# A change to a kernel

A Trainium2 kernel in Tile. Each change is traced through the code before it is run; then its result is given, and at the end why.

## The inputs

From the reference program:

~~~python
D_MODEL = 1024
BATCH = 1
SEQ = 256
DEPTH = 1
N_MEM = 256
HEAD_DIM = 64
FOX_HEADS = D_MODEL // HEAD_DIM
FOX_W = FOX_HEADS * HEAD_DIM
SB_HEADS = D_MODEL // HEAD_DIM
SB_W = SB_HEADS * HEAD_DIM
LRU_W = D_MODEL
LRU_BLOCKS = D_MODEL // HEAD_DIM
LRU_BW = LRU_W // LRU_BLOCKS
LRU_CONV = 4
LRU_C = 8.0
MEM_HEADS = 4
MEM_HD = D_MODEL // MEM_HEADS
MEM_W = MEM_HEADS * MEM_HD
N_BRANCH = 4
BRANCH_W = D_MODEL
D_FF = ((8 * D_MODEL // 3 + 255) // 256) * 256
FFN_CONV = 3
Q_BLOCK = 128
EPS = 1e-6
N_IN = 3 * FOX_W + FOX_HEADS + 2 * LRU_W + 3 * SB_W + MEM_W + N_BRANCH * D_MODEL
DEPTH_2 = 2
GRID_W = 64
CTX_LEN = 256
N_HEADS = 8
N_KV_HEADS = 2
HEAD_DIM_2 = 128
Q_PER_KV = N_HEADS // N_KV_HEADS
ROPE_THETA = 10000.0
GLA_HEADS = 4
GLA_DK = D_MODEL // 2 // GLA_HEADS
GLA_DV = D_MODEL // GLA_HEADS
GLA_RANK = 16
GLA_TAU = 16.0
GLA_CHUNK = 64
CONV_CH = D_MODEL
CONV_WIDTH = 31
D_FF_2 = -(-8 * D_MODEL // (3 * 256)) * 256
ALPHA = (2.0 * DEPTH_2) ** 0.25
def setup_inputs(seed=0):
    out = dict(first_inputs(seed))
    for name, value in second_inputs(seed + 1).items():
        if name != "x":
            out[name + "_2"] = value
    return out
def setup_inputs(seed=0):
    import zlib
    import numpy as np
    out = dict(_drawn_inputs(seed))
    spreads = {}
    factors = {'attn_norm_g': 6.676,
     'mem_norm_g': 8.0,
     'fox_q_norm_g': 8.0,
     'fox_k_norm_g': 8.0,
     'lru_conv_b': 5.65,
     'lru_b_a': 8.0,
     'lru_b_x': 8.0,
     'mem_q_norm_g': 8.0,
     'mem_k_norm_g': 8.0,
     'b_gate': 8.0,
     'ffn_norm_g': 4.93,
     'ffn_conv_b': 8.0,
     'ctx_2': 8.0,
     'c_ctx_2': 8.0,
     'b_ada_2': 6.706,
     'q_norm_2': 8.0,
     'k_norm_2': 8.0,
     'w_att_o_2': 7.4,
     'gla_w_a2_2': 8.0,
     'gla_b_a_2': 8.0,
     'gla_norm_2': 8.0,
     'conv_b_dw_2': 8.0,
     'conv_ln_g_2': 8.0,
     'conv_ln_b_2': 8.0}
    for name, (base, spread) in spreads.items():
        noise = np.random.default_rng([zlib.crc32(name.encode()), seed]).standard_normal(out[name].shape)
        drawn = base * np.exp(spread * noise) if base else spread * noise
        out[name] = jnp.asarray(drawn.astype(out[name].dtype))
    for name, factor in factors.items():
        out[name] = (out[name] * factor).astype(out[name].dtype)
    return out
~~~

## The kernel

This version passes the check below. Parts that the changes do not touch are left out, as marked.

~~~python
import math
from contextlib import ExitStack, contextmanager
from itertools import chain
import numpy as np
import concourse.bass as bass
import concourse.tile as tile
from concourse import mybir
F32 = mybir.dt.float32
F32R = mybir.dt.float32r
I32 = mybir.dt.int32
U8 = mybir.dt.uint8
AF = mybir.ActivationFunctionType
ALU = mybir.AluOpType
AX = mybir.AxisListType
P = 128
D = 1024
T = 256
KT = 8
FT = 22
EPS = 1e-6
ALPHA = 4.0 ** 0.25
# ... lines 22 to 24 left out
for _n, _w in (("foxq", D), ("foxk", D), ("foxv", D), ("foxf", 16), ("lrux", D), ("lrug", D),
               ("sbq", D), ("sbk", D), ("sbv", D), ("memq", D), ("gates", 4 * D)):
    C1[_n] = (_o, _o + _w)
    _o += _w
C2 = {}
_o = 0
for _n, _w in (("k", 256), ("v", 256), ("kg", 512), ("vg", D), ("glr", 32), ("q", D), ("qg", 512),
# ... lines 32 to 39 stand in the diff
         ("foxq", "F", 8), ("foxk", "F", 8), ("foxv", "V", 8),
         ("sbq", "F", 8), ("sbk", "F", 8), ("sbv", "V", 8), ("memq", "F", 8)]
    p += [(f"gb{n}", "F", 16) for n in range(4)]
    p += [("out", "F", 8), ("gu", "F", 2 * FT), ("dn", "D", 24)]
    for l in range(2):
# ... lines 45 to 51 stand in the diff
        o += n
    return pos, o
POS, NUNITS = _plan()
PV = {}
_o = 0
for _n, _w in (("attn_g", 8), ("mem_g", 8), ("bf", 1), ("fqg", 2), ("fkg", 2), ("lcw", 32), ("lcb", 8), ("lba", 8),
               ("lbx", 8), ("lam", 8), ("mqg", 2), ("mkg", 2), ("bgate", 32), ("ffn_g", 8), ("fcw", 66), ("fcb", 22),
               *[(f"{n}{l}", w) for l in range(2) for n, w in (
                   ("qn", 1), ("kn", 1), ("gn", 2), ("dw", 248), ("dwb", 8), ("clg", 8), ("clb", 8),
                   ("l1g", 8), ("l1b", 8), ("l2g", 8), ("l2b", 8), ("bada", 48))],
               ("c", 16)):
    PV[_n] = (_o, _o + _w)
    _o += _w
# ... lines 65 to 71 stand in the diff
CB = {}
_o = 0
for _n, _w in (("b64", P), ("nT", P), ("nones", P), ("cmask", T), ("smask", P), ("samask", P)):
    CB[_n] = (_o, _o + _w)
    _o += _w
NCB = _o
def _consts():
    c = np.zeros((P, NCC), np.float32)
    c1 = np.zeros((P, NCB), np.float32)
    i = np.arange(P)
    def put(n, v):
        d, t = (c, CC) if n in CC else (c1, CB)
        d[:, t[n][0]:t[n][1]] = v
    put("ident", np.eye(P))
# ... lines 86 to 92 stand in the diff
    put("smask", (i[:, None] < i[None]).astype(np.float32))
    put("samask", np.where(i[:, None] < i[None], 0.0, -BIG))
    t = np.arange(T)
    inv = 10000.0 ** (-np.arange(0, 64, 2, dtype=np.float32) / np.float32(64))
    inv = inv.astype(np.float32)
    ang = np.concatenate([(t // 64).astype(np.float32)[:, None] * inv, (t % 64).astype(np.float32)[:, None] * inv], -1)
    co, si = np.cos(ang).T, np.sin(ang).T
    put("cosx", np.concatenate([co, co], 0))
    put("sinx", np.concatenate([-si, si], 0))
    g = np.zeros((P, len(LEVELS), P), np.float32)
    for n, s in enumerate(LEVELS):
# ... lines 104 to 108 left out
def _pack(x):
    ws = np.zeros((NUNITS, P, 1024), np.float32)
    def f(m):
        return m.reshape(KT, P, m.shape[1] // P, P).transpose(2, 1, 0, 3)
    def putf(name, m):
        u = f(m)
        ws[POS[name]:POS[name] + len(u)] = u.reshape(len(u), P, 1024)
    def putpair(name, a, b):
        u = np.stack([f(a), f(b)], 1)
        u = u.reshape(-1, P, 1024)
        ws[POS[name]:POS[name] + len(u)] = u
    def putv(name, m):
# ... lines 121 to 137 stand in the diff
    putv("memv", wk[:, D:])
    for n in ("lrux", "lrug", "foxq", "foxk", "sbq", "sbk", "memq"):
        putf(n, w[:, slice(*C1[n])])
    for n in ("foxv", "sbv"):
        putv(n, w[:, slice(*C1[n])])
    g = w[:, slice(*C1["gates"])]
    for n in range(4):
        putpair(f"gb{n}", g[:, n * D:(n + 1) * D], x["w_branch"][0, n])
# ... lines 146 to 152 stand in the diff
        def col(n):
            return w[:, slice(*C2[n])]
        def per_head(m):
            return m.reshape(D, -1, P)[:, :, order].reshape(D, -1)
# ... lines 157 to 161 left out
        putv(f"vg{l}", col("vg"))
        gl = np.zeros((D, P), np.float32)
# ... lines 164 to 166 left out
        glu = col("glu")
        putpair(f"glu{l}", glu[:, D:], glu[:, :D])
        ga = col("gates")
        for n, o in enumerate(("w_att_o_2", "w_gla_o_2", "w_conv_o_2")):
# ... lines 171 to 177 stand in the diff
        v = v.reshape(-1, P).T
        a, b = PV[n]
        pv[:, a:a + v.shape[1]] = v
    vec("attn_g", x["attn_norm_g"][0])
    vec("mem_g", x["mem_norm_g"][0])
    pv[:16, PV["bf"][0]] = x["b_forget"][0]
    for n, k in (("fqg", "fox_q_norm_g"), ("fkg", "fox_k_norm_g")):
        pv[:64, PV[n][0]] = x[k][0]
        pv[64:, PV[n][0] + 1] = x[k][0]
# ... lines 187 to 210 left out
    cc = np.stack([x["c_2"][0].reshape(KT, P), x["c_ctx_2"].reshape(KT, P)], -1)
    pv[:, PV["c"][0]:PV["c"][1]] = cc.transpose(1, 0, 2).reshape(P, 16)
    wl = np.zeros((P, 2, KT, P), np.float32)
# ... lines 214 to 217 left out
    wff = x["w_in"][0][:, slice(*C1["foxf"])].reshape(KT, P, 16).transpose(1, 0, 2)
# ... lines 219 to 225 left out
    tok = np.stack([fm(x["x"][0]), fm(x["mem"][0]), fm(x["ctx_2"][0])])
# ... lines 227 to 231 left out
def run(*gens):
    for g in gens:
        for _ in g:
            pass
def step(g, n):
    for _ in range(n):
        if next(g, g) is g:
            return False
    return True
def weave(*parts):
    live = list(parts)
    while live:
        live = [(g, n) for g, n in live if step(g, n)]
# ... lines 245 to 255 left out
class Builder:
    AHEAD = 2
    def __init__(self, tc, a, ctx, order=None):
        self.tc, self.nc, self.a, self.ctx = tc, tc.nc, a, ctx
        self.n_lo = 0
        self.lo_pool = (3, 5)
        self.order, self.asked, self.ready = order, [], []
        self.n_ready = 0
# ... lines 264 to 269 stand in the diff
        self.stp = ep(name="stp", bufs=1, space=bass.MemoryType.PSUM)
    def act(self, out, in_, f=AF.Copy, **k):
        return self.nc.scalar.activation(out, in_, f, **k)
    def tt(self, out, a, b, op, eng=None):
        return (eng or self.nc.vector).tensor_tensor(out=out, in0=a, in1=b, op=op)
    def stt(self, out, a, s, b, op0, op1):
        return self.nc.vector.scalar_tensor_tensor(out=out, in0=a, scalar=s, in1=b, op0=op0, op1=op1)
# ... lines 277 to 279 left out
    def mm(self, out, l, r, start=True, stop=True, **k):
# ... lines 281 to 290 left out
    def cst(self, n):
        if n in CC:
            return self.cc[:, slice(*CC[n])]
        return self.cb[:, slice(*CB[n])]
    @contextmanager
    def pool(self, name, side=None):
        kw = {} if side is None else {"side": side}
        with self.tc.tile_pool(name=name, bufs=1, reuse_waits="tile", **kw) as p:
            yield p
    @contextmanager
    def phase(self, name, t1=6, t2=6, t4=0):
        old = getattr(self, "tmp", None)
        with self.pool(name) as p:
            self.tmp = (p, {"t1": t1, "t2": t2, "t4": t4})
            yield p
        self.tmp = old
    def t(self, name, w=T, rows=P):
        p, bufs = self.tmp
        tag = "t1" if w <= T else "t2" if w <= 512 else "t4"
        return p.tile([rows, w], F32, tag=tag, name=name, bufs=bufs[tag])
# ... lines 311 to 316 left out
    def split(self, src, hi, lo, eng=None):
        self.act(hi, src)
        self.tt(lo, src, hi.bitcast(F32), ALU.subtract, eng or self.lo_eng())
# ... lines 320 to 322 left out
    def unit(self, idx, n=1024):
        if self.order is None:
            self.asked.append((idx, n))
            return Null(), Null()
        assert self.order[len(self.asked)] == (idx, n)
        self.asked.append((idx, n))
        while self.n_ready < min(len(self.asked) + self.AHEAD, len(self.order)):
            self.ready.append(self.load(*self.order[self.n_ready]))
            self.n_ready += 1
        return self.ready.pop(0)
    def load(self, idx, n):
        raw = self.wp.tile([P, 1024], F32, tag="raw", name="raw", bufs=3)
# ... lines 335 to 340 left out
    def mm3(self, o, w, x, nk, xk, first=True, last=True):
        hi, lo = w
        xh, xl = x
        c = lambda t, k: t[:, k * P:(k + 1) * P]
        for k in range(nk):
            self.mm(o, c(hi, k), xh(xk + k), start=first and k == 0, stop=False)
        for k in range(nk):
            self.mm(o, c(hi, k), xl(xk + k), start=False, stop=False)
        for k in range(nk):
            self.mm(o, c(lo, k), xh(xk + k), start=False, stop=last and k == nk - 1)
    def pair(self, name, i, h, n=2):
        hh, hl = h
        ps = self.mmp.tile([P, 512], F32, tag="mm", name="mm")
# ... lines 354 to 357 left out
    def proj_pair(self, name, ft, ha, hb, N):
        out = []
        ps = None
        for j, (hh, hl) in enumerate((ha, hb)):
            if N == 512 or j == 0:
                ps = self.mmp.tile([P, 512], F32, tag="mm", name="mm")
            o = ps[:, :N] if N == 512 else ps[:, j * N:(j + 1) * N]
            w = self.unit(POS[name] + 2 * ft + j)
            self.mm3(o, w, (lambda k, hh=hh: hh[:, k], lambda k, hl=hl: hl[:, k]), KT, 0)
            out.append(o)
        return out
    def tok(self, name, c, h):
        hh, hl = h
        w = [self.unit(POS[name] + 2 * c + j) for j in range(2)]
        ps = self.mmp.tile([P, 512], F32, tag="mm", name="mm")
        for t in range(2):
            n = 0
            for x, part in ((hh, 0), (hl, 0), (hh, 1)):
                for k in range(KT):
                    wk = w[k // 4][part][:, (k % 4) * T:(k % 4 + 1) * T]
                    self.mm(ps[:, t * T:(t + 1) * T], x[:, k, t * P:(t + 1) * P], wk, start=n == 0, stop=n == 23)
                    n += 1
        return ps.rearrange("p (t c) -> p t c", t=2)
    def rsqrt(self, ps, w, n):
        v, r, t = self.t("nv", w), self.t("nr", w), self.t("nt", w)
        self.ts(v, ps, 1.0 / n, EPS, ALU.mult, ALU.add)
        self.ts(r.bitcast(I32), v.bitcast(I32), -0.5, float(0x5F377000), ALU.mult, ALU.add)
        for c in (1.5009, 1.5000006):
            self.tt(t, r, r, ALU.mult)
            self.stt(t, t, -0.5, v, ALU.mult, ALU.mult)
# ... lines 388 to 394 stand in the diff
        ps = self.st()[:, :T]
        self.mm(ps, self.ones(), s)
        return ps
    def total_sq(self, x):
        ps = self.st()[:, :T]
        for f in range(0, KT, 4):
# ... lines 401 to 403 left out
            self.tt(a, a, b, ALU.add)
            for j in range(2):
                self.mm(ps, self.ones(), a[:, j * T:(j + 1) * T], start=f + j == 0, stop=f + j == 5)
        return ps
    def rms_h(self, x, g, hh, hl):
        r = self.rsqrt(self.total_sq(x), T, D)
        for f in range(KT):
            t = self.t("ht")
            self.stt(t, x[:, f], self.pvc(g, f), r, ALU.mult, ALU.mult)
            self.split(t, hh[:, f], hl[:, f])
# ... lines 414 to 417 left out
    def modulate(self, x, xc, sc, sh, hh, hl):
        r = self.ln_core(x, xc)
        for f in range(KT):
            t = self.t("ht")
            self.stt(t, xc[:, f], sc[:, f:f + 1], r, ALU.mult, ALU.mult)
            self.act(hh[:, f], t, AF.Identity, bias=sh[:, f:f + 1])
            self.stt(hl[:, f], t, sh[:, f:f + 1], hh[:, f].bitcast(F32), ALU.add, ALU.subtract)
    def post(self, z, g, b):
        r = self.ln_core(z, z)
        for f in range(KT):
            t = self.t("ht")
            self.stt(t, z[:, f], self.pvc(g, f), r, ALU.mult, ALU.mult)
            self.act(z[:, f], t, AF.Identity, bias=self.pvc(b, f))
    def attend(self, q, segs, vt, nd, evac):
        nk = len(segs) * T
        nkt = nk // P
        prs = []
        for qt in range(2):
# ... lines 436 to 444 left out
            self.ts(pr[:, :nk], pr[:, :nk], rs, None, ALU.mult)
            prs.append(pr)
        pts = []
        for i in range(0, nkt, 2):
            ps = self.ps("pt")
            for kt in range(i, i + 2):
                for qt in range(2):
                    o = (kt - i) * T + qt * P
                    self.nc.tensor.transpose(ps[:, o:o + P], prs[qt][:, kt * P:(kt + 1) * P], self.cst("ident"))
            pt = self.t("ptsb", 512)
            (self.act if i == 0 else self.nc.vector.tensor_copy)(pt, ps)
            pts.append(pt)
        ov = self.ps("av")
        for d in range(nd):
            for kt in range(nkt):
# ... lines 460 to 498 stand in the diff
            weave((fox, 2), (self.branch(1, h, yl, acc, False), 1))
            ys = newy()
            stick = self.stick(h, ys, bp)
            step(stick, 3)
            bf = self.branch(0, h, yf, acc, False)
            weave((stick, 3), (bf, 1))
            run(bf)
            run(self.branch(2, h, ys, acc, False))
            mx = newy()
# ... lines 508 to 518 stand in the diff
                self.act(gp[:, 2:], pg)
                c = self.t("cv")
                w = lambda i: self.pvc("fcw", i * FT + ft)
                self.ts(c, gp[:, 0:T], w(0), self.pvc("fcb", ft), ALU.mult, ALU.add)
                self.stt(c, gp[:, 1:1 + T], w(1), c, ALU.mult, ALU.add)
# ... lines 524 to 530 stand in the diff
        for f in range(KT):
            self.act(mx[0][:, f], acc[:, f], scale=0.5)
            self.stt(mx[1][:, f], acc[:, f], 0.5, mx[0][:, f].bitcast(F32), ALU.mult, ALU.subtract)
    def gated(self, name, ft, h, y, acc, first, bias):
        pg, py = self.proj_pair(name, ft, h, y, T)
        t = self.t("gt")
        self.act(t, pg, AF.Tanh, bias=bias, scale=0.5)
        if first:
            self.stt(acc[:, ft], t, 1.0, py, ALU.add, ALU.mult)
        else:
            self.stt(t, t, 1.0, py, ALU.add, ALU.mult)
            self.tt(acc[:, ft], acc[:, ft], t, ALU.add, self.nc.gpsimd)
    def branch(self, n, h, y, acc, first):
        for ft in range(KT):
            self.gated(f"gb{n}", ft, h, y, acc, first, self.hbg[:, n * 8 + ft:n * 8 + ft + 1])
            yield
    def mem_kv(self, mh, mk, mv):
        for f in range(0, KT, 2):
            self.mem_norm(self.pair("memk", f, mh), mk[:, f:f + 2], self.pvs("mkg"))
            yield
            self.act(mv[:, :, f * P:f * P + T], self.tok("memv", f // 2, mh))
            yield
    def mem(self, h, mk, mv, y):
        for f in range(0, KT, 2):
            mq = self.t("mq", 512).rearrange("p (f n) -> p f n", n=T)
            self.mem_norm(self.pair("memq", f, h), mq, self.mqg)
            self.attend([mq[:, 0], mq[:, 1]], [[mk[:, f], mk[:, f + 1]]],
                        lambda kt, d: mv[:, kt, (f + d) * P:(f + d + 1) * P], 2,
                        lambda ov: [self.psplit(ov[:, d * T:(d + 1) * T], y[0][:, f + d], y[1][:, f + d])
                                    for d in range(2)])
            yield
    def mem_norm(self, ps, out, g):
        raw, sq = self.t("hraw", 512), self.t("hsq", 512)
# ... lines 564 to 571 left out
    def lru(self, h, y, bp):
        nc = self.nc
        for f in range(0, KT, 2):
            ps = self.pair("lrux", f, h)
            xc = bp.tile([P, 2, T], F32, tag="xc", name="xc", bufs=2)
# ... lines 577 to 598 left out
    def lru_tile(self, f, xc, ga, y):
        nc = self.nc
        ps = self.ps("lr")
# ... lines 602 to 608 left out
        self.act(av, nl, AF.Exp, scale=-1.0)
# ... lines 610 to 613 left out
        self.tt(ix, ix, th, ALU.mult)
        nc.vector.tensor_tensor_scan(out=th, data0=av, data1=ix, initial=0.0, op0=ALU.mult, op1=ALU.add)
        self.stt(th, th, 0.25, ga, ALU.mult, ALU.mult)
        self.split(th, y[0][:, f], y[1][:, f])
    def fox(self, h, y, bp):
        nc = self.nc
        ps = self.st()
        wf = self.wff
        n = 0
        for x, w in ((h[0], wf[0]), (h[1], wf[0]), (h[0], wf[1])):
            for k in range(KT):
                self.mm(ps[:16, :T], w[:, k * 16:(k + 1) * 16], x[:, k], start=n == 0, stop=n == 23)
                n += 1
        z, e = self.t("fz", rows=16), self.t("fe", rows=16)
        ncf = bp.tile([16, T], F32, tag="ncf", name="ncf")
        self.act(z, ps[:16, :T], AF.Identity, bias=self.pvc("bf")[:16])
# ... lines 630 to 636 stand in the diff
        def norm(ps, tag, g):
            raw, sq = self.t("hraw", 512), self.t("hsq", 512)
            self.act(raw, ps)
            self.act(sq, ps, AF.Square)
            st = self.st()
            self.mm(st, self.cst("b64"), sq)
            r = self.rsqrt(st, 512, 64)
            out = [bp.tile([P, 2, T], F32, tag=f"{tag}{i}", name=f"{tag}{i}", bufs=2) for i in range(2)]
            for i in range(2):
                self.stt(flat(out[i]), raw, g[:, i:i + 1], r, ALU.mult, ALU.mult)
            return out
        spare = (64, 0)
        for f in range(0, KT, 2):
            qz = norm(self.pair("foxq", f, h), "qz", self.fqg)
            for i, row in enumerate(spare):
# ... lines 652 to 682 left out
                nc.tensor.transpose(pt[:, o:o + P], s[:, c:c + P], self.cst("ident"))
# ... lines 684 to 688 left out
        self.act(out, out, AF.Exp, scale=-1.0)
# ... lines 690 to 718 left out
    def stick_head(self, q, k):
# ... lines 720 to 722 left out
        self.mm(z[:, :T], k[:, :P], q)
        self.mm(z[:, T:384], k[:, P:], q[:, P:], start=False, skip_group_check=True)
        e = self.t("se", 384)
        self.softplus_abs(e, z[:, :384])
        self.stt(e, z[:, :384], 0.0, e, ALU.max, ALU.add)
        self.tt(dg(e), dg(e), self.cst("smask").unsqueeze(1).to_broadcast([P, 2, P]), ALU.mult, nc.gpsimd)
        kw = dict(start=False, stop=True, skip_group_check=True)
        self.mm(z[:, :T], self.cst("nT"), e[:, :T], **kw)
        self.mm(z[:, P:T], self.cst("nones"), e[:, T:384], **kw)
        self.mm(z[:, T:384], self.cst("nT"), e[:, T:384], **kw)
        w = self.t("sw", 384)
        self.tt(dg(w), dg(z[:, :384]), self.cst("samask").unsqueeze(1).to_broadcast([P, 2, P]), ALU.add)
# ... lines 735 to 768 stand in the diff
    def ada_steps(self, l, out):
        nc = self.nc
        for g in range(6):
            ps = self.adp.tile([P, 512], F32, tag="ad", name="ad")
            for k in range(KT):
                raw = self.wp.tile([P, 1024], F32, tag="raw", name="wada", bufs=3)
                nc.sync.dma_start(raw, self.a["wa"][l * 48 + g * KT + k])
                for j in range(4):
                    self.mm(ps[j * 32:(j + 1) * 32, :T], self.sc[:, k], raw[:, j * T:(j + 1) * T], start=k == 0,
                            stop=k == KT - 1)
                if k < KT - 1:
                    yield
            s = self.cp.tile([P, T], F32, tag="adas", name="adas")
            self.act(s, ps[:, :T])
            pt = ps[:, T:]
            for b in range(2):
                nc.tensor.transpose(pt[:, b * P:(b + 1) * P], s[:, b * P:(b + 1) * P], self.cst("ident"))
            for v in range(2):
                src = pt.rearrange("p (b j c) -> p j b c", b=2, j=4)[:, :, :, v]
                o = PV[f"bada{l}"][0] + g * 8
                self.tt(out[v][:, g * 8:(g + 1) * 8].rearrange("p (j b) -> p j b", b=2), src,
                        self.pv[:, o:o + 8].rearrange("p (j b) -> p j b", b=2), ALU.add)
# ... lines 791 to 793 left out
            yield
    def qk_norm(self, ps, out, g):
        raw, sq = self.t("hraw", 512), self.t("hsq", 512)
# ... lines 797 to 809 left out
    def gla_in(self, l, h, bp, with_q):
# ... lines 811 to 813 left out
        vg = [None, None]
# ... lines 815 to 822 left out
        def pair(hp):
# ... lines 824 to 829 left out
            vg[hp] = bp.tile([P, 2, 512], F32, tag="vg", name="vg", bufs=2)
# ... lines 831 to 834 left out
    def kv_in(self, l, h, bp, tag=""):
# ... lines 836 to 838 left out
        self.act(vt, self.tok(f"v{l}", 0, h))
        return kt, vt
    def gates_cum(self, glr, hp):
        nc = self.nc
        cum = self.t("cum", 1024).rearrange("p (d h n) -> p d h n", d=2, h=2)
        for d in range(2):
            ps = self.ps("gz")
            for i in range(2):
                hd = 2 * hp + i
                self.mm(ps[:, i * T:(i + 1) * T], self.w2[:, d, hd * P:(hd + 1) * P], glr)
            e = self.t("ge", 512)
            self.softplus_abs(e, ps)
            self.stt(e, ps, 0.0, e, ALU.min, ALU.subtract)
            for i in range(2):
# ... lines 853 to 859 stand in the diff
        nc = self.nc
        cum = self.gates_cum(glr, hp)
        yield
        if new_S is not None:
            self.gla_state(hp, qk, vg, cum, new_S)
            yield
        qkp = qk[:, 2 * hp:2 * hp + 2]
# ... lines 867 to 869 left out
        for li, sz in enumerate(LEVELS):
            nb = T // (2 * sz)
            F = self.t("gF", 1024).rearrange("p (h w n) -> p h w n", h=2, w=2)
            for i in range(2):
                v = lambda t: t.rearrange("p (b two s) -> p b two s", two=2, s=sz)
                B, C, FQ, FK = v(cum[:, 0, i]), v(cum[:, 1, i]), v(F[:, i, 0]), v(F[:, i, 1])
# ... lines 876 to 896 left out
        ps = self.ps("ga").rearrange("p (h b n) -> p h b n", h=2, n=P)
# ... lines 898 to 933 left out
    def gla_state(self, hp, qk, vg, cum, S):
# ... lines 935 to 938 left out
        self.act(w, w, AF.Exp, scale=1.0 / 16.0)
        for d in range(2):
            self.tt(w[:, d], w[:, d], qk[:, 2 * hp:2 * hp + 2, 1], ALU.mult)
        for i in range(2):
            hd = 2 * hp + i
            pt = self.ps("gt")
            for d in range(2):
                for jt in range(2):
                    c = (2 * d + jt) * P
                    nc.tensor.transpose(pt[:, c:c + P], w[:, d, i, jt * P:(jt + 1) * P], self.cst("ident"))
            kt = self.t("gkt", 512)
            self.act(kt, pt)
            ps = self.ps("gs").rearrange("p (d n) -> p d n", d=2)
            for d in range(2):
                for jt in range(2):
                    c = (2 * d + jt) * P
# ... lines 955 to 965 stand in the diff
                     for c in "hl")
    def ctx_memory(self, l, h, bp, keep):
        qk, vg, glr, gates, pairs = self.gla_in(l, h, bp, False)
        S = keep.tile([P, 2, 4, T], F32, tag="ct", name="S")
        run(gates, pairs[0])
        cum = self.gates_cum(glr, 0)
        self.gla_state(0, qk, vg, cum, S)
        run(pairs[1])
        cum = self.gates_cum(glr, 1)
        self.gla_state(1, qk, vg, cum, S)
        kt, vt = self.kv_in(l, h, keep)
        return kt, vt, S
    def attention(self, l, h, y, kt, vt, mem, bp):
        nd = 1
        for f in range(0, KT, 2):
            q = bp.tile([P, 2, T], F32, tag="q", name="q", bufs=2)
# ... lines 982 to 993 left out
        for ft, yp in enumerate(yps):
# ... lines 995 to 1002 left out
    def glu(self, l, h, yps):
        nc = self.nc
        for ft, yp in enumerate(yps):
            pg, pa = self.proj_pair(f"glu{l}", ft, h, h, T)
            t = self.t("gt")
            self.act(t, pg, AF.Tanh, scale=0.5)
            nc.gpsimd.memset(yp[:, :15], 0.0)
            nc.gpsimd.memset(yp[:, 15 + T:], 0.0)
            self.stt(yp[:, 15:15 + T], t, 1.0, pa, ALU.add, ALU.mult)
            yield
    def mix(self, l, h, x, ada, mem, bp, keep, then=None):
        nc = self.nc
        self.act(x, x, scale=ALPHA)
        qk, vg, glr, gates, pairs = self.gla_in(l, h, bp, True)
        S = mem[2] if mem else None
        new_S = None if mem else keep.tile([P, 2, 4, T], F32, tag="S", name="S")
        gla = [self.gla_pair(l, hp, qk, vg, glr, S, new_S) for hp in range(2)]
        run(gates)
        kt, vt = self.kv_in(l, h, bp if mem else keep, "x" if mem else "")
        if mem:
            self.rope(kt)
# ... lines 1024 to 1031 stand in the diff
                yield
        att = self.attention(l, h, ya, kt, vt, mem, bp)
        conv = self.conv(l, yps, ca)
        side = chain(pairs[0], self.glu(l, h, yps), pairs[1])
        step(att, 1)
        for i in range(16):
            step(att, 1)
            step(side, 1)
            if i >= 4:
                step(gla[0], 1)
# ... lines 1042 to 1047 stand in the diff
            step(g0, 1)
            step(conv, 2)
        run(gla[1], g0)
        yg = newy()
        for f in range(0, KT, 2):
# ... lines 1053 to 1055 left out
            for j in range(2):
                sj = s[:, j * T:(j + 1) * T]
                self.tt(sj, sj, qk[:, f // 2, j], ALU.mult, nc.gpsimd)
                self.split(sj, yg[0][:, f + j], yg[1][:, f + j])
            step(conv, 2)
        g1 = gated(1, yg)
        step(g1, 3)
        run(conv)
        yc = newy()
        r = self.ln_core(ca, ca)
        for f in range(KT):
            t = self.t("ht")
            self.stt(t, ca[:, f], self.pvc(f"clg{l}", f), r, ALU.mult, ALU.mult)
            self.act(t, t, AF.Silu, bias=self.pvc(f"clb{l}", f))
            self.split(t, yc[0][:, f], yc[1][:, f])
        run(g1, gated(2, yc))
# ... lines 1072 to 1074 left out
        self.halve(acc, mx)
        for f in range(0, KT, 2):
            ps = self.pair(f"out{l}", f, mx)
            for j in range(2):
                self.stt(x[:, f + j], ps[:, j * T:(j + 1) * T], ada[:, 16 + f + j:17 + f + j], x[:, f + j],
# ... lines 1080 to 1119 stand in the diff
            self.ts(t, self.pvs(n), 0.5, None, ALU.mult)
        self.spl, e = c("spl", 8), c("spe", 8)
        self.softplus_abs(e, self.pvs("lam"))
        self.ts(self.spl, self.pvs("lam"), 0.0, None, ALU.min)
        self.tt(self.spl, e, self.spl, ALU.subtract)
        self.ts(self.spl, self.spl, 4.0, None, ALU.mult)
        self.fqg = c("fqgs", 2)
        self.ts(self.fqg, self.pvs("fqg"), 0.125, None, ALU.mult)
        self.mqg = c("mqgs", 2)
        self.ts(self.mqg, self.pvs("mqg"), 1.0 / 16.0, None, ALU.mult)
        self.qns = c("qns", 2)
        for l in range(2):
            self.ts(self.qns[:, l:l + 1], self.pvc(f"qn{l}"), P ** -0.5, None, ALU.mult)
        self.hm = c("hm", 2)
        nc.gpsimd.memset(self.hm, 0.0)
        nc.gpsimd.memset(self.hm[:64, 0:1], 0.125)
        nc.gpsimd.memset(self.hm[64:, 1:2], 0.125)
        for l in range(2):
            self.ts(self.pvs(f"dw{l}"), self.pvs(f"dw{l}"), 0.5, None, ALU.mult)
        self.sc = cp.tile([P, KT, 32], F32, tag="sc", name="sc")
        nc.gpsimd.memset(self.sc, 0.0)
        self.act(self.sc[:, :, 0:2], self.pvs("c").rearrange("p (k v) -> p k v", v=2), AF.Silu)
class Tiles:
    def __init__(self, t):
        self.t = t
    def __getitem__(self, i):
        return self.t[i[1]][(i[0],) + i[2:]]
def program(tc, a, out, stage, order):
    nc = tc.nc
    with ExitStack() as ctx:
        b = Builder(tc, a, ctx, order)
# ... lines 1151 to 1184 stand in the diff
def build(tc, a, out, stage="all"):
    order = program(Null(), Null(), Null(), stage, None)
    program(tc, a, out, stage, order)
def kernel(**inputs):
    import concourse.bacc as _bacc
    from concourse.bass_utils import run_bass_kernel_spmd as _run
# ... lines 1191 to 1200 left out
~~~

## The check

Each version is built for the chip and then run in the instruction-level simulator with its race detector on. The run must end, and the outputs must be finite and agree with the reference within bounds. A version can fail by a data race, a semaphore race, a deadlock, NaN or inf, wrong values, a read of memory that it has not written, or a refusal by the build. The simulator fills memory that was never written with NaN and refuses most reads of bytes that still belong to an earlier tile. Tile gives a tile its slot at its first write; tiles of one tag take their slots in the order in which the code first writes them, while other ready work may be reordered; a deadlock over slots is found when the kernel is built.

## Change 1, to the kernel above

~~~diff
--- before.py
+++ after.py
@@ -32,8 +32,7 @@
                ("r", D), ("glu", 2 * D), ("gates", 3 * D)):
     C2[_n] = (_o, _o + _w)
     _o += _w
-HALVES = ((6, 5), (6, 5))
-WHOLE = ((8, 8, 6),)
+CHUNKS = (8, 8, 6)
 LEVELS = (128, 64, 32, 16, 8, 4, 2, 1)
 def _plan():
     p = [("memk", "F", 8), ("memv", "V", 8), ("lrux", "F", 8), ("lrug", "F", 8),
@@ -45,7 +44,7 @@
         p += [(f"k{l}", "F", 2), (f"v{l}", "V", 2), (f"kg{l}", "F", 4), (f"vg{l}", "V", 8), (f"glr{l}", "F", 1),
               (f"q{l}", "F", 8), (f"qg{l}", "F", 4), (f"r{l}", "F", 8), (f"glu{l}", "F", 16)]
         p += [(f"gb{n}_{l}", "F", 16) for n in range(3)]
-        p += [(f"out{l}", "F", 8), (f"gu{l}", "F", 2 * FT), (f"dn{l}", "D", 32 if l == 0 else 24)]
+        p += [(f"out{l}", "F", 8), (f"gu{l}", "F", 2 * FT), (f"dn{l}", "D", 24)]
     pos, o = {}, 0
     for name, _, n in p:
         pos[name] = o
@@ -65,7 +64,7 @@
 NPV = _o
 CC = {}
 _o = 0
-for _n, _w in (("ident", P), ("ones", T), ("cosx", T), ("sinx", T)):
+for _n, _w in (("ident", P), ("cosx", T), ("sinx", T)):
     CC[_n] = (_o, _o + _w)
     _o += _w
 NCC = _o
@@ -86,7 +85,6 @@
     put("b64", i[:, None] // 64 == i[None] // 64)
     put("nT", -(i[:, None] >= i[None]).astype(np.float32))
     put("nones", -1.0)
-    put("ones", 1.0)
     m = np.zeros((P, T), np.float32)
     m[:, P:] = np.where(i[None] <= i[:, None], 0.0, -BIG)
     put("cmask", m)
@@ -121,17 +119,15 @@
         n = m.shape[1] // T
         u = m.reshape(2, 4, P, n, T).transpose(3, 0, 2, 1, 4).reshape(2 * n, P, 1024)
         ws[POS[name]:POS[name] + len(u)] = u
-    def putd(name, m, sets):
-        o, k0 = POS[name], 0
-        for chunks in sets:
-            for ft in range(KT):
-                k = k0
-                for n in chunks:
-                    blk = m[k * P:(k + n) * P, ft * P:(ft + 1) * P]
-                    ws[o, :, :n * P] = blk.reshape(n, P, P).transpose(1, 0, 2).reshape(P, n * P)
-                    k += n
-                    o += 1
-            k0 += sum(chunks)
+    def putd(name, m):
+        o = POS[name]
+        for ft in range(KT):
+            k = 0
+            for n in CHUNKS:
+                blk = m[k * P:(k + n) * P, ft * P:(ft + 1) * P]
+                ws[o, :, :n * P] = blk.reshape(n, P, P).transpose(1, 0, 2).reshape(P, n * P)
+                k += n
+                o += 1
     w = x["w_in"][0]
     wk = x["w_mem_kv"][0]
     putf("memk", wk[:, :D])
@@ -146,7 +142,7 @@
     putf("out", x["w_out"][0])
     up = x["w_up"][0]
     putpair("gu", up[:, :FT * P], up[:, FT * P:])
-    putd("dn", x["w_down"][0], WHOLE)
+    putd("dn", x["w_down"][0])
     order = np.concatenate([np.arange(0, P, 2), np.arange(1, P, 2)])
     for l in range(2):
         w = x["w_in_2"][l]
@@ -171,7 +167,7 @@
             putpair(f"gb{n}_{l}", ga[:, n * D:(n + 1) * D], x[o][l])
         putf(f"out{l}", x["w_out_2"][l])
         putpair(f"gu{l}", x["w_ff_gate_2"][l], x["w_ff_up_2"][l])
-        putd(f"dn{l}", x["w_ff_down_2"][l], HALVES if l == 0 else WHOLE)
+        putd(f"dn{l}", x["w_ff_down_2"][l])
     wa = x["w_ada_2"].reshape(2, KT, P, 6, 1024).transpose(0, 3, 1, 2, 4).reshape(96, P, 1024)
     pv = np.zeros((P, NPV), np.float32)
     def vec(n, v):
@@ -264,6 +260,12 @@
         ep = lambda **k: ctx.enter_context(tc.tile_pool(**k))
         self.cp = ep(name="cp", bufs=1)
         self.wp = ep(name="wp", bufs=3)
+        cp = self.cp
+        self.cc = cp.tile([P, NCC], F32, tag="cc", name="cc")
+        self.pv = cp.tile([P, NPV], F32, tag="pv", name="pv")
+        self.gm = cp.tile([P, len(LEVELS), P], U8, tag="gm", name="gm")
+        self.ones_t = cp.tile([P, T], F32, tag="ones", name="ones")
+        self.nc.gpsimd.memset(self.ones_t, 1.0)
         self.mmp = ep(name="mmp", bufs=3, space=bass.MemoryType.PSUM)
         self.adp = ep(name="adp", bufs=1, space=bass.MemoryType.PSUM)
         self.atp = ep(name="atp", bufs=3, space=bass.MemoryType.PSUM)
@@ -388,7 +390,7 @@
             self.stt(r, t, c, r, ALU.add, ALU.mult)
         return r
     def ones(self):
-        return self.cst("ones")[:, :P]
+        return self.ones_t[:, :P]
     def total(self, x):
         s = self.t("fsum")
         self.nc.vector.tensor_reduce(out=s, in_=x.rearrange("p f n -> p n f"), axis=AX.X, op=ALU.add)
@@ -460,39 +462,51 @@
                 self.mm(ov[:, d * T:(d + 1) * T], vt(kt, d), pts[kt // 2][:, kt % 2 * T:kt % 2 * T + T], start=kt == 0,
                         stop=kt == nkt - 1)
         evac(ov)
-    def block1(self, xt, fill):
+    def block1(self, xt, ct, fill):
         nc = self.nc
         with self.pool("b1") as bp, self.phase("b1t", t1=7, t2=7):
-            hh = bp.tile([P, KT, T], F32R, tag="hh", name="hh")
-            hl = bp.tile([P, KT, T], F32R, tag="hl", name="hl")
-            h = (hh, hl)
             def newy():
                 return tuple(Tiles([bp.tile([P, T], F32R, tag="y" + c, name="y" + c, bufs=16) for _ in range(KT)])
                              for c in "hl")
-            self.cb = bp.tile([P, NCB], F32, tag="cb", name="cb")
             memt = bp.tile([P, KT, T], F32, tag="acc", name="memt")
-            nc.sync.dma_start(memt, self.a["tok"][1])
+            for i in range(0, KT, 2):
+                nc.sync.dma_start(memt[:, i:i + 2], self.a["tok"][1, :, i:i + 2])
+            nc.sync.dma_start(self.pv, self.a["pv"])
             mh = newy()
             self.rms_h(memt, "mem_g", *mh)
-            self.rms_h(xt, "attn_g", hh, hl)
+            mk = bp.tile([P, KT, T], F32, tag="mk", name="mk")
+            mv = bp.tile([P, 2, D], F32, tag="mv", name="mv")
+            kv = self.mem_kv(mh, mk, mv)
+            step(kv, 1)
+            nc.sync.dma_start(xt, self.a["tok"][0])
+            h = self.new_h()
+            self.rms_h(xt, "attn_g", *h)
+            self.setup()
+            self.cb = bp.tile([P, NCB], F32, tag="cb", name="cb")
+            nc.sync.dma_start(self.cb, self.a["cst1"])
             wr = self.t("wfr", P)
-            nc.scalar.dma_start(self.cb, self.a["cst1"])
-            nc.scalar.dma_start(wr, self.a["wff"].rearrange("p k c -> p (k c)"))
+            nc.sync.dma_start(wr, self.a["wff"].rearrange("p k c -> p (k c)"))
             self.wff = [bp.tile([P, P], F32R, tag=f"wff{q}", name=f"wff{q}") for q in "hl"]
             self.split(wr, *self.wff, eng=nc.vector)
-            mk = bp.tile([P, KT, T], F32, tag="mk", name="mk")
-            mv = bp.tile([P, 2, D], F32, tag="mv", name="mv")
-            run(self.mem_kv(mh, mk, mv))
+            run(kv)
+            nc.sync.dma_start(ct, self.a["tok"][2])
             acc = bp.tile([P, KT, T], F32, tag="acc", name="acc")
             ym = newy()
-            mem = self.mem(h, mk, mv, ym)
-            run(mem)
+            run(self.mem(h, mk, mv, ym))
             self.wl = bp.tile([P, 2, KT, P], F32, tag="mk", name="wl")
-            nc.scalar.dma_start(self.wl, self.a["wl"])
+            nc.sync.dma_start(self.wl, self.a["wl"])
+            gf = bp.tile([P, len(LEVELS), P], F32, tag="mv", name="gf")
+            nc.sync.dma_start(gf, self.a["gm"])
+            nc.vector.tensor_copy(self.gm, gf)
             yl = newy()
             lru = self.lru(h, yl, bp)
             step(lru, 1)
-            weave((self.branch(3, h, ym, acc, True), 1), (lru, 1))
+            b3 = self.branch(3, h, ym, acc, True)
+            for _ in range(8):
+                step(b3, 1)
+                step(lru, 1)
+                step(fill, 1)
+            run(b3, lru)
             yf = newy()
             fox = self.fox(h, yf, bp)
             step(fox, 3)
@@ -508,11 +522,9 @@
             self.halve(acc, mx)
             for f in range(0, KT, 2):
                 self.residual(xt, self.pair("out", f, mx), f)
-        with self.pool("b1f") as bp, self.phase("b1ft", t1=10, t2=4):
-            hh = bp.tile([P, KT, T], F32R, tag="hh", name="hh")
-            hl = bp.tile([P, KT, T], F32R, tag="hl", name="hl")
-            self.rms_h(xt, "ffn_g", hh, hl)
-            step(fill, 8)
+            h = self.new_h()
+            self.rms_h(xt, "ffn_g", *h)
+        with self.pool("b1f") as bp, self.phase("b1ft", t1=10, t2=6):
             def hidden(ft, pg):
                 gp = bp.tile([P, 2 + T], F32, tag="gp", name="gp", bufs=3)
                 nc.gpsimd.memset(gp[:, :2], 0.0)
@@ -524,7 +536,7 @@
                 self.stt(c, gp[:, 2:2 + T], w(2), c, ALU.mult, ALU.add)
                 self.act(c, c, AF.Silu)
                 return c
-            self.ffn("gu", "dn", (hh, hl), T, WHOLE, hidden, lambda ps, f, si: self.residual(xt, ps, f), bp)
+            yield from self.ffn("gu", "dn", h, hidden, lambda ps, f: self.residual(xt, ps, f), bp)
     def residual(self, xt, ps, ft):
         self.tt(xt[:, ft:ft + 2], ps.rearrange("p (f n) -> p f n", n=T), xt[:, ft:ft + 2], ALU.add)
     def halve(self, acc, mx):
@@ -630,7 +642,7 @@
         self.softplus_abs(e, z)
         self.ts(z, z, 0.0, None, ALU.min)
         self.tt(e, e, z, ALU.subtract)
-        nc.vector.tensor_tensor_scan(out=ncf, data0=self.cst("ones")[:16], data1=e, initial=0.0, op0=ALU.mult,
+        nc.vector.tensor_tensor_scan(out=ncf, data0=self.ones_t[:16], data1=e, initial=0.0, op0=ALU.mult,
                                      op1=ALU.add)
         cm = self.cst("cmask")
         rows = ((0, P), (P, 384))
@@ -735,34 +747,30 @@
         self.act(dg(w), dg(w), AF.Exp)
         self.act(w[:, P:T], z[:, P:T], AF.Exp)
         return w
-    def ffn(self, gu, dn, h, N, sets, hidden, down, bp):
-        hb = 13 if N == 512 else 22
+    def ffn(self, gu, dn, h, hidden, down, bp):
+        hid = []
+        for ft in range(FT):
+            pg, pu = self.proj_pair(gu, ft, h, h, T)
+            s = hidden(ft, pg)
+            self.tt(s, s, pu, ALU.mult)
+            a = bp.tile([P, T], F32R, tag="hidh", name="hidh", bufs=FT)
+            b = bp.tile([P, T], F32R, tag="hidl", name="hidl", bufs=FT)
+            self.split(s, a, b)
+            hid.append((a, b))
+            yield
         base = POS[dn]
-        ft = 0
-        for si, chunks in enumerate(sets):
-            nk = sum(chunks)
-            hid = []
-            for _ in range(nk):
-                pg, pu = self.proj_pair(gu, ft, h, h, N)
-                s = hidden(ft, pg)
-                self.tt(s, s, pu, ALU.mult)
-                a = bp.tile([P, N], F32R, tag="hidh", name="hidh", bufs=hb)
-                b = bp.tile([P, N], F32R, tag="hidl", name="hidl", bufs=hb)
-                self.split(s, a, b)
-                hid.append((a, b))
-                ft += 1
-            g = 512 // N
-            for f in range(0, KT, g):
-                ps = self.mmp.tile([P, 512], F32, tag="mm", name="mm")
-                for j in range(g):
-                    k = 0
-                    for ci, n in enumerate(chunks):
-                        w = self.unit(base, n * P)
-                        base += 1
-                        self.mm3(ps[:, j * N:(j + 1) * N], w, (lambda q: hid[q][0], lambda q: hid[q][1]), n, k,
-                                 first=ci == 0, last=ci == len(chunks) - 1)
-                        k += n
-                down(ps, f, si)
+        for f in range(0, KT, 2):
+            ps = self.mmp.tile([P, 512], F32, tag="mm", name="mm")
+            for j in range(2):
+                k = 0
+                for n in CHUNKS:
+                    w = self.unit(base, n * P)
+                    base += 1
+                    self.mm3(ps[:, j * T:(j + 1) * T], w, (lambda q: hid[q][0], lambda q: hid[q][1]), n, k,
+                             first=k == 0, last=k + n == FT)
+                    k += n
+            down(ps, f)
+            yield
     def ada(self, l):
         out = [self.cp.tile([P, 48], F32, tag=f"ada{l}{v}", name=f"ada{l}{v}") for v in range(2)]
         return out, self.ada_steps(l, out)
@@ -853,7 +861,7 @@
                 o, a = cum[:, d, i], e[:, i * T:(i + 1) * T]
                 if d:
                     o, a = o[:, ::-1], a[:, ::-1]
-                nc.vector.tensor_tensor_scan(out=o, data0=self.cst("ones"), data1=a, initial=0.0, op0=ALU.mult,
+                nc.vector.tensor_tensor_scan(out=o, data0=self.ones_t, data1=a, initial=0.0, op0=ALU.mult,
                                              op1=ALU.add)
         return cum
     def gla_pair(self, l, hp, qk, vg, glr, S, new_S):
@@ -955,11 +963,12 @@
                     self.mm(ps[:, d], kt[:, c:c + P], vg[hp][:, jt, i * T:(i + 1) * T], start=jt == 0,
                             stop=jt == 1)
             self.act(S[:, :, hd], ps)
-    def new_h(self, bp):
-        return tuple(bp.tile([P, KT, T], F32R, tag="h" + c, name="h" + c) for c in "hl")
-    def modulated(self, x, ada, bp, h):
-        xc = bp.tile([P, KT, T], F32, tag="D", name="xc")
-        self.modulate(x, xc, ada[:, 8:16], ada[:, 0:8], *h)
+    def new_h(self, pool=None):
+        return tuple((pool or self.hp).tile([P, KT, T], F32R, tag="h" + c, name="h" + c) for c in "hl")
+    def modulated(self, x, ada, j, h=None):
+        h = h or self.new_h()
+        xc = self.hp.tile([P, KT, T], F32, tag="D", name="xc")
+        self.modulate(x, xc, ada[:, j * 8 + 8:j * 8 + 16], ada[:, j * 8:j * 8 + 8], *h)
         return h
     def new_y(self, bp):
         return tuple(Tiles([bp.tile([P, T], F32R, tag="y" + c, name="y" + c, bufs=12) for _ in range(KT)])
@@ -1024,8 +1033,8 @@
         yps = [bp.tile([P, T + 30], F32, tag="yp", name="yp", bufs=8) for _ in range(KT)]
         newy = lambda: self.new_y(bp)
         ya = newy()
-        ca = bp.tile([P, KT, T], F32, tag="D", name="ca")
-        acc = bp.tile([P, KT, T], F32, tag="acc", name="acc")
+        ca = self.hp.tile([P, KT, T], F32, tag="D", name="ca")
+        acc = None
         def gated(n, y):
             for ft in range(KT):
                 self.gated(f"gb{n}_{l}", ft, h, y, acc, n == 0, 0.0)
@@ -1042,6 +1051,12 @@
             if i >= 6:
                 step(conv, 1)
         run(att, side, gla[0])
+        acc = bp.tile([P, 4, T], F32, tag="vg", name="acc", bufs=2)
+        acc = [acc[:, f] for f in range(4)]
+        for _ in range(2):
+            a = bp.tile([P, 2, T], F32, tag="q", name="acc", bufs=2)
+            acc += [a[:, 0], a[:, 1]]
+        acc = Tiles(acc)
         g0 = gated(0, ya)
         for _ in range(8):
             step(gla[1], 2)
@@ -1080,40 +1095,20 @@
                          ALU.mult, ALU.add)
         self.post(x, f"l1g{l}", f"l1b{l}")
         return kt, vt, new_S
-    def layer_ffn(self, l, xs, mods, bp, fill):
-        ns = len(xs)
-        N = ns * T
-        hh = bp.tile([P, KT, N], F32R, tag="hh", name="hh")
-        hl = bp.tile([P, KT, N], F32R, tag="hl", name="hl")
-        for s in range(ns):
-            c = slice(s * T, (s + 1) * T)
-            xc = bp.tile([P, KT, T], F32, tag="xc", name="xc", bufs=ns)
-            self.modulate(xs[s], xc, mods[s][:, 32:40], mods[s][:, 24:32], hh[:, :, c], hl[:, :, c])
-            self.act(xs[s], xs[s], scale=ALPHA)
-        fill()
+    def layer_ffn(self, l, h, x, ada, bp):
+        self.act(x, x, scale=ALPHA)
         def hidden(ft, pg):
-            t = self.t("cv", N)
+            t = self.t("cv")
             self.act(t, pg, AF.Silu)
             return t
-        def down(ps, f, si):
+        def down(ps, f):
             for j in range(2):
-                fi, s = (f + j, 0) if N == T else (f, j)
-                self.stt(xs[s][:, fi], ps[:, j * T:(j + 1) * T], mods[s][:, 40 + fi:41 + fi], xs[s][:, fi],
+                self.stt(x[:, f + j], ps[:, j * T:(j + 1) * T], ada[:, 40 + f + j:41 + f + j], x[:, f + j],
                          ALU.mult, ALU.add)
-        self.ffn(f"gu{l}", f"dn{l}", (hh, hl), N, HALVES if l == 0 else WHOLE, hidden, down, bp)
-    def setup(self, xt, ct):
+        return self.ffn(f"gu{l}", f"dn{l}", h, hidden, down, bp)
+    def setup(self):
         nc, cp = self.nc, self.cp
-        self.cc = cp.tile([P, NCC], F32, tag="cc", name="cc")
-        self.pv = cp.tile([P, NPV], F32, tag="pv", name="pv")
-        nc.scalar.dma_start(self.pv, self.a["pv"])
-        nc.scalar.dma_start(self.cc, self.a["cst"])
-        nc.sync.dma_start(xt, self.a["tok"][0])
-        nc.scalar.dma_start(ct, self.a["tok"][2])
-        self.gm = cp.tile([P, len(LEVELS), P], U8, tag="gm", name="gm")
-        with self.pool("gmf") as p:
-            gf = p.tile([P, len(LEVELS), P], F32, tag="gf", name="gf")
-            nc.scalar.dma_start(gf, self.a["gm"])
-            nc.vector.tensor_copy(self.gm, gf)
+        nc.sync.dma_start(self.cc, self.a["cst"])
         c = lambda n, w: cp.tile([P, w], F32, tag=n, name=n)
         self.hbg, self.hba, self.hbx = c("hbg", 32), c("hba", 8), c("hbx", 8)
         for t, n in ((self.hbg, "bgate"), (self.hba, "lba"), (self.hbx, "lbx")):
@@ -1151,34 +1146,48 @@
         rp = ctx.enter_context(b.pool("xp", "right"))
         xt = rp.tile([P, KT, T], F32, tag="xt", name="xt")
         ct = rp.tile([P, KT, T], F32, tag="ct", name="ct")
-        b.setup(xt, ct)
-        ada0, fill0 = b.ada(0)
-        ada1, fill1 = b.ada(1)
-        if stage in ("all", "b1"):
-            b.block1(xt, fill0)
+        b.hp = ctx.enter_context(b.pool("hp"))
+        (ax0, ac0), fill0 = b.ada(0)
+        (ax1, ac1), fill1 = b.ada(1)
+        ffn = b.block1(xt, ct, fill0)
+        for i in range(FT):
+            step(ffn, 1)
+            step(fill0, 2)
+        run(fill0)
+        if stage == "all":
+            h = b.modulated(ct, ac0, 0)
+        run(ffn)
         if stage == "b1":
             nc.sync.dma_start(out, xt)
             return b.asked
-        run(fill0)
-        with b.pool("m0") as bp, b.phase("m0t", t1=5, t2=6, t4=3):
-            h = b.modulated(ct, ada0[1], bp, b.new_h(bp))
-            nxt = []
-            mem = b.mix(0, h, ct, ada0[1], None, bp, bp,
-                        lambda: nxt.append(b.modulated(xt, ada0[0], bp, b.new_h(bp))))
-            b.mix(0, nxt[0], xt, ada0[0], mem, bp, bp)
-        with b.pool("f0") as bp, b.phase("f0t", t1=7, t2=4):
-            b.layer_ffn(0, [ct, xt], [ada0[1], ada0[0]], bp, lambda: step(fill1, 24))
-        with b.pool("m1") as bp, b.phase("m1t", t1=5, t2=6, t4=3):
-            b.post(ct, "l2g0", "l2b0")
-            hc = b.modulated(ct, ada1[1], bp, b.new_y(bp))
-            step(fill1, 8)
-            b.post(xt, "l2g0", "l2b0")
-            h = b.modulated(xt, ada1[0], bp, b.new_h(bp))
-            mem = b.ctx_memory(1, hc, bp, rp)
-            step(fill1, 8)
-            b.mix(1, h, xt, ada1[0], mem, bp, bp)
-        with b.pool("f1") as bp, b.phase("f1t", t1=7, t2=4):
-            b.layer_ffn(1, [xt], [ada1[0]], bp, lambda: run(fill1))
+        nxt = []
+        with b.pool("m0") as bp, b.phase("m0t", t1=7, t2=8, t4=3):
+            mem = b.mix(0, h, ct, ac0, None, bp, bp, lambda: nxt.append(b.modulated(xt, ax0, 0)))
+            b.mix(0, nxt[0], xt, ax0, mem, bp, bp, lambda: nxt.append(b.modulated(ct, ac0, 24 // 8)))
+        with b.pool("h2") as h2:
+            with b.pool("f0") as bp, b.phase("f0t", t1=10, t2=6):
+                ffn = b.layer_ffn(0, nxt[1], ct, ac0, bp)
+                for i in range(FT):
+                    step(ffn, 1)
+                    step(fill1, 1)
+                h = b.modulated(xt, ax0, 3)
+                run(ffn)
+                b.post(ct, "l2g0", "l2b0")
+                hc = b.modulated(ct, ac1, 0, b.new_h(h2))
+                ffn = b.layer_ffn(0, h, xt, ax0, bp)
+                for i in range(8):
+                    step(ffn, 1)
+                    step(fill1, 1)
+                run(ffn)
+                b.post(xt, "l2g0", "l2b0")
+                h = b.modulated(xt, ax1, 0)
+            with b.pool("m1") as bp, b.phase("m1t", t1=7, t2=8, t4=3):
+                mem = b.ctx_memory(1, hc, bp, rp)
+                b.mix(1, h, xt, ax1, mem, bp, bp)
+                h = b.modulated(xt, ax1, 3)
+        run(fill1)
+        with b.pool("f1") as bp, b.phase("f1t", t1=10, t2=6):
+            run(b.layer_ffn(1, h, xt, ax1, bp))
             b.post(xt, "l2g1", "l2b1")
         nc.sync.dma_start(out, xt)
         return b.asked
~~~

### Trace

1. Hunks in order.
 - `HALVES`/`WHOLE` become `CHUNKS = (8, 8, 6)`; `dn0` goes from 32 to 24 units; `putd` loses its set loop.
 - The `ones` column leaves `CC`. `ones_t`, `cc`, `pv` and `gm` are made in `__init__`; a GpSimd memset fills `ones_t`.
 - `block1` becomes a generator. Its loads are reordered, `setup()` moves into it, `gf` shares tag `mv`, and h goes to pool `hp`.
 - `ffn` becomes a generator over one stream, with 22 hidden yields and 4 down yields.
 - `new_h` and `modulated` use `hp` tags `hh`, `hl`, `D`, each with one slot.
 - `mix` takes `ca` from `hp` `D`; `acc` is made from one `vg` tile and two `q` tiles.
 - `layer_ffn` takes one stream; `setup` shrinks.
 - `program` interleaves `fill0`/`fill1` with `ffn` and adds pool `h2`.

2. Weight packing against `ffn`. `putd` writes 8 × 3 = 24 units for each name, with 8+8+6 = 22 = FT blocks. `ffn` walks f = 0,2,4,6, j = 0,1 and three chunks, giving 24 units in the order ft = f+j. `first=k == 0` holds on chunk 0, and `last=k + n == FT` holds on 16+6. The two column halves share one bank, but half 0 completes before half 1 starts. A later `start` in that bank clears written bits and leaves data alone, as the Trainium skill states on PSUM. Half 0 therefore survives.

3. Who writes the constants before their first read? `pv` is loaded before `rms_h(memt, "mem_g", ...)`. `ones_t` is set by memset at construction. `step(kv, 1)` uses `pvs("mkg")`; the body of `mem_norm` is partly left out. `cc` is loaded in `setup()`, before `run(self.mem(...))` transposes with `ident`. `self.sc` is made in `setup()`, and the first `step(fill, 1)` comes later. `cb` is loaded before `fox` reads `b64`. The new memset is an SBUF write on GpSimd, which is legal; the scans read `ones_t[:16]` and `ones_t`, both width T. Closed on the printed lines.

4. Tags `mk` and `mv` in `b1`. `wl` takes the slot of `mk` and `gf` that of `mv`. Both are written after `run(self.mem(h, mk, mv, ym))` has emitted its last reads. `memt` and `acc` share `acc`, and `memt` is last read in `rms_h`. Each new first write waits only on older readers, so no cycle forms.

5. One-slot `hh`/`hl` in `hp`: can a new h wait on a reader that comes after it? In `program` the first `step(ffn, 1)` runs all of `block1` and stops after hidden tile 0. 22 steps emit tiles 0 to 21. `h = b.modulated(ct, ac0, 0)` follows, when every projection read of the former h is already emitted. In `f0`, 22 steps pass before `b.modulated(xt, ax0, 3)`, and `hc` goes to its own pool `h2`. In `mix`, the call site of `then` lies in left-out lines. The printed `run(g1, gated(2, yc))` just before them ends the printed reads of h and follows the printed reads of `ca`. The printed lines show no cycle.

6. `acc` over `vg` and `q`. It is allocated after `run(att, side, gla[0])`. The attention's four `q` tiles have been used, and `vg[0]` has had `gla[0]` as its reader. `gla[1]` still needs `vg[1]`, but the new `vg` tile is the third of two slots and can take that of `vg[0]`. Sizes: [P,4,T] is 4096 bytes and [P,2,512] is 4096 bytes; the `q` tiles are 2048 bytes each. `Tiles.__getitem__` turns `acc[:, 5]` into `t[5][(slice,)]`, a [P,T] view. `gated` binds `acc` late, and its generators first run after the assignment. Closed.

7. `fill0` counts. One group of `ada_steps` has eight yields: seven by `if k < KT - 1: yield` and one at its end. Six groups make 48. `block1` takes 8, then 22 trips of `step(fill0, 2)` ask for 44; 52 exceeds 48, and `run(fill0)` follows anyway. `modulated(ct, ac0, 0)` and every later read of `ax0`/`ac0` come after it. Closed.

8. `fill1` counts. Are its groups written before each read of `ax1` and `ac1`?
 - The first loop in `f0` takes 22 steps. After 16, groups 0 and 1 are in, so columns 0 to 15 exist. `hc = b.modulated(ct, ac1, 0, ...)` reads 8:16 and 0:8, which are written.
 - The second loop takes 8, for a total of 30. Steps 1 to 24 finish groups 0, 1 and 2, columns 0 to 23. Steps 25 to 30 emit only k = 0 to 5 of group 3, with no write to `out[v]`.
 - `h = b.modulated(xt, ax1, 0)` reads columns 0 to 15: written.
 - In `m1`, `mix(1, h, xt, ax1, ...)` reads `ada[:, 16 + f + j:17 + f + j]`, columns 16 to 23: written.
 - Then `h = b.modulated(xt, ax1, 3)` reads `ada[:, 32:40]` and `ada[:, 24:32]`. Those are groups 4 and 3.

9. Does anything advance `fill1` between step 30 and that read? `ctx_memory` and `mix` receive only `ax1`, tiles and pools; `mix` is called without `then`. Neither is handed `fill1`, and the left-out lines of `mix` hold no argument through which to reach it. The next line touching it is `run(fill1)`, which stands after the `with b.pool("h2")` block ends. Before the change, the `layer_ffn` of `f0` took 24 steps and `m1` another 16, 40 in all, which finished group 4 before the final modulation. The new code reaches only 30.

10. What the read returns. `ada10` lies in `cp`, with `bufs=1` and a tag of its own. Its columns 0 to 23 are already written, so the tile has its slot. Program order puts the read first, and Tile makes the later writes of columns 24 to 39 wait for it as write-after-read. There is thus no race and no cycle. `cp` is opened first and is never released, so these bytes belong to no earlier tile. They hold the NaN fill. `self.stt(t, xc[:, f], sc[:, f:f + 1], r, ...)` multiplies by NaN for every f, and `self.act(hh..., bias=sh...)` adds NaN. The result enters `hh`/`hl`, then the last `ffn`, then `xt` and the output.

11. Remaining places. `layer_ffn` scales x by ALPHA after the modulation in all three calls. `S` takes tag `ct` in `rp` after `hc` has been computed from `ct`. In `f1`, `ada[:, 40 + f + j...]` is read after `run(fill1)`. Space in `m1`, where `h2` adds 16 KiB, cannot be totalled, because several tiles of `gla_in` are left out.

12. Weighing. The early read in step 9 is fixed by program order and occurs on every schedule. It involves no overlap and no circular wait. As the simulator gives NaN for unwritten bytes, the forecast is NaN from the last layer's modulation. A report naming it a read of unwritten memory is the near alternative. An SBUF overflow in `m1` is possible but unshown.

Verdict before the run: it produces NaN or inf (chance of passing: 4 in 100).

### Result

The version read memory that it had not written, or went out of bounds.

~~~text
RuntimeError: Attempt to read data for sbuf tensor ada10_88 (id: 14) accessed memory that's uninitialized
~~~

## Trying a fix

Steps 8 to 10 found it: `ada10` in the message is `ax1`, whose columns 24 to 39 are unwritten at 30 steps when `b.modulated(xt, ax1, 3)` reads them. The repair must supply ten more steps before that read; `run(fill1)` can still finish group 5.

~~~diff
--- before.py
+++ after.py
@@ -1184,4 +1184,5 @@
             with b.pool("m1") as bp, b.phase("m1t", t1=7, t2=8, t4=3):
                 mem = b.ctx_memory(1, hc, bp, rp)
+                step(fill1, 10)
                 b.mix(1, h, xt, ax1, mem, bp, bp)
                 h = b.modulated(xt, ax1, 3)
~~~

Steps 31 to 40 finish groups 3 and 4, so columns 24 to 39 are written before the modulation; the last eight steps write columns 40 to 47 before `f1` reads them. No pool or tile kind is added, so space should stay as it was. The extra loads only enter tag `raw` earlier, and each is consumed at once. The main risk is a fault in the last feed-forward that the first error hid, or a value mismatch; a pass is likely. Chance of passing: 88 in 100.

The patched version passed the check.

The run confirms that 40 steps before the last modulation suffice; the patched version was not run on a chip. The patch cures the fault: `step(fill1, 10)` stands before `mix`, and `run(fill1)` keeps the last eight steps for group 5. It gives up part of the deferral, since eight steps instead of 18 now follow `m1`. The printed lines show no other place to mend. The change's other hunks passed only together.

## Why change 1 failed

A tile filled piecewise holds only the slices whose groups were emitted before the read. That order comes from the code: Tile makes later writes wait for an earlier read and cannot move them in front of it. The simulator's refusal of unwritten bytes decides the outcome.

A chip would be harmed: on every schedule the scale and shift come from whatever bytes lie there, so the output would be wrong (not run).

The trace in hindsight. The cause was right, but the outcome named was not the one met. Steps 8 and 9 decided it, and their counts hold.

Step 12 is false in "the forecast is NaN from the last layer's modulation": the simulator refused the read itself. That step did name this as the near alternative. Step 10 is false in the same way where it says "The result enters `hh`/`hl`, then the last `ffn`, then `xt` and the output": the run stopped at the read, so no NaN travelled on. Its sentence before that, in which `self.stt` multiplies by NaN and `self.act` adds it, describes arithmetic on the unwritten columns that the run did not reach either. The verdict of NaN or inf falls with it.

The run reached the simulator, so step 11's open `m1` space sum produced no refusal by the build. Steps 3 and 5 rested partly on left-out lines of `mem_norm` and `mix`; the patched version passed with those lines unchanged.

To carry over. When a generator that fills a tile piecewise is re-paced, count its steps up to each slice read of that tile and check that the group writing the slice has finished. A full run of the generator placed after the read does not help.
